# A change to a kernel

A Trainium2 kernel in Tile. Each change is traced through the code before it is run; then its result is given, and at the end why.

## The inputs

From the reference program:

~~~python
D_MODEL = 1024
BATCH = 1
SEQ = 512
DEPTH = 2
DA_HEADS = 4
DA_QK_DIM = 64
DA_V_DIM = 2 * DA_QK_DIM
RET_HEADS = 4
RET_QK_DIM = 64
RET_V_DIM = 64
RET_CHUNK = 128
SC_WIDTH = 256
SC_GROUPS = 4
CONV_W = 3
D_FF = 2816
REL_BUCKETS = 32
REL_MAX_DIST = 128
ROPE_THETA = 10000.0
Q_BLOCK = 128
EPS = 1e-6
N_BRANCH = 3
DA_QK_W = DA_HEADS * 2 * DA_QK_DIM
DA_V_W = DA_HEADS * DA_V_DIM
RET_QK_W = RET_HEADS * RET_QK_DIM
RET_V_W = RET_HEADS * RET_V_DIM
IN_SPLITS = (DA_QK_W, DA_QK_W, DA_V_W,
             RET_QK_W, RET_QK_W, RET_V_W, RET_V_W,
             SC_WIDTH, SC_WIDTH, SC_WIDTH,
             N_BRANCH * D_MODEL)
IN_WIDTH = 2 * DA_QK_W + DA_V_W + 2 * RET_QK_W + 2 * RET_V_W + 3 * SC_WIDTH + N_BRANCH * D_MODEL
kernel_name = "hybrid_gated_diffattn_retention_shortconv"
_drawn_inputs = setup_inputs
def setup_inputs(seed: int = 0) -> dict:
    key = jax.random.key(seed)
    ks = jax.random.split(key, 24)
    f32 = jnp.float32
    nrm = lambda k, shape, s: jax.random.normal(k, shape, f32) * s
    gain = lambda k, shape: 1.0 + 0.05 * jax.random.normal(k, shape, f32)
    return {
        "x": nrm(ks[0], (BATCH, SEQ, D_MODEL), 1.0),
        "rel_bias": nrm(ks[1], (REL_BUCKETS, DA_HEADS), 0.5),
        "norm_mix_g": gain(ks[2], (DEPTH, D_MODEL)),
        "w_in": nrm(ks[3], (DEPTH, D_MODEL, IN_WIDTH), D_MODEL ** -0.5),
        "b_gate": nrm(ks[4], (DEPTH, N_BRANCH * D_MODEL), 0.02),
        "da_q_norm_g": gain(ks[5], (DEPTH, DA_QK_DIM)),
        "da_k_norm_g": gain(ks[6], (DEPTH, DA_QK_DIM)),
        "da_lambda": nrm(ks[7], (DEPTH, 4, DA_QK_DIM), 0.1),
        "da_subln_g": gain(ks[8], (DEPTH, DA_V_DIM)),
        "ret_norm_g": gain(ks[9], (DEPTH, RET_V_DIM)),
        "sc_conv_w": nrm(ks[10], (DEPTH, CONV_W, SC_WIDTH), CONV_W ** -0.5),
        "sc_conv_b": nrm(ks[11], (DEPTH, SC_WIDTH), 0.02),
        "w_branch_da": nrm(ks[12], (DEPTH, DA_V_W, D_MODEL), DA_V_W ** -0.5),
        "w_branch_ret": nrm(ks[13], (DEPTH, RET_V_W, D_MODEL), RET_V_W ** -0.5),
        "w_branch_sc": nrm(ks[14], (DEPTH, SC_WIDTH, D_MODEL), SC_WIDTH ** -0.5),
        "w_out": nrm(ks[15], (DEPTH, D_MODEL, D_MODEL), 0.5 * D_MODEL ** -0.5),
        "norm_ffn_g": gain(ks[16], (DEPTH, D_MODEL)),
        "w_ffn_in": nrm(ks[17], (DEPTH, D_MODEL, 2 * D_FF), D_MODEL ** -0.5),
        "ffn_conv_w": nrm(ks[18], (DEPTH, CONV_W, D_FF), CONV_W ** -0.5),
        "ffn_conv_b": nrm(ks[19], (DEPTH, D_FF), 0.02),
        "w_ffn_out": nrm(ks[20], (DEPTH, D_FF, D_MODEL), 0.5 * D_FF ** -0.5),
    }
def setup_inputs(seed=0):
    import zlib
    import numpy as np
    out = dict(_drawn_inputs(seed))
    spreads = {}
    factors = {'b_gate': 8.0,
     'da_q_norm_g': 3.538,
     'da_k_norm_g': 3.935,
     'da_subln_g': 3.94,
     'ret_norm_g': 4.405,
     'sc_conv_b': 7.136,
     'ffn_conv_b': 7.273}
    for name, (base, spread) in spreads.items():
        noise = np.random.default_rng([zlib.crc32(name.encode()), seed]).standard_normal(out[name].shape)
        drawn = base * np.exp(spread * noise) if base else spread * noise
        out[name] = __import__('jax').numpy.asarray(drawn.astype(out[name].dtype))
    for name, factor in factors.items():
        out[name] = (out[name] * factor).astype(out[name].dtype)
    return out
~~~

## The kernel

This version passes the check below. Lines that stand in the diff are not repeated here, as marked.

~~~python
import math
from contextlib import ExitStack
import numpy as np
import concourse.bass as bass
import concourse.tile as tile
from concourse import mybir
from concourse.masks import make_identity
# ... lines 8 to 13 stand in the diff
PSUM = bass.MemoryType.PSUM
DRAM = bass.MemoryType.DRAM
P = 128
D = 1024
S = 512
DEPTH = 2
KT = D // P
ST = S // P
H = 4
DFF = 2816
FT = DFF // P
GROUPS = (8, 7, 7)
BUCKETS = 32
# ... lines 27 to 38 stand in the diff
    wp = ctx.enter_context(tc.tile_pool(name="wp", bufs=3))
    tp = ctx.enter_context(tc.tile_pool(name="tp", bufs=1))
    sp = ctx.enter_context(tc.tile_pool(name="sp", bufs=4))
    pm = ctx.enter_context(tc.tile_pool(name="pm", bufs=4, space=PSUM))
    pa = ctx.enter_context(tc.tile_pool(name="pa", bufs=4, space=PSUM))
    dr = ctx.enter_context(tc.tile_pool(name="dr", bufs=1, space=DRAM))
# ... lines 45 to 58 stand in the diff
        return pm.tile([P, S], F32, tag="main", name=name)
    def aux(name):
        return pa.tile([P, S], F32, tag="aux", name=name)
    def weights(src, name):
        n = src.shape[1]
        with tc.high_priority():
            raw = wp.tile([P, n], F32, tag="raw", name="raw_" + name, padded_shape=[P, D])
            nc.sync.dma_start(raw, src)
            hi = wp.tile([P, n], F32R, tag="hi", name="hi_" + name, padded_shape=[P, D])
            lo = wp.tile([P, n], F32R, tag="lo", name="lo_" + name, padded_shape=[P, D])
            A.copy(hi, raw)
            V.tensor_tensor(lo, raw, hi.bitcast(F32), ALU.subtract)
        return hi, lo
    def mm3(o, a, b, start, stop):
        T.matmul(o, a[0], b[0], start=start, stop=False)
        T.matmul(o, a[0], b[1], start=False, stop=False)
        T.matmul(o, a[1], b[0], start=False, stop=stop)
    def split(src, hi, lo, g=None):
        if g is None:
            A.copy(hi, src)
            V.tensor_tensor(lo, src, hi.bitcast(F32), ALU.subtract)
        else:
            A.activation(hi, src, AF.Copy, scale=g)
            V.scalar_tensor_tensor(lo, src, g, hi.bitcast(F32), ALU.mult, ALU.subtract)
        return hi, lo
    def split2(src, t, g=None):
        n = src.shape[-1]
        return split(src, t[:, 0, :n], t[:, 1, :n], g)
    ident = cp.tile([P, P], F32, name="ident")
# ... lines 88 to 95 stand in the diff
    pars = []
    for l in range(DEPTH):
        p_ = cp.tile([P, NPAR], F32, name=f"par{l}")
        nc.scalar.dma_start(p_, par[l])
# ... lines 100 to 106 stand in the diff
    rb = cp.tile([BUCKETS + 1, H], F32, name="rb")
    V.memset(rb[BUCKETS : BUCKETS + 1], -BIG)
    nc.scalar.dma_start(rb[:BUCKETS], relb)
    cuts = ((0, 512), (512, 640))
    oh = []
    for a, b in cuts:
        t = temp(f"oh{a}", b - a)[: BUCKETS + 1]
        nc.scalar.dma_start(t, onehot[:, a:b])
        oh.append(t)
    bias_t = cp.tile([P, H, S], F32, name="bias_t")
    for h in range(H):
        rbb = temp(f"rbb{h}", P)[: BUCKETS + 1]
        V.tensor_copy(rbb, rb[:, h : h + 1].broadcast_to([BUCKETS + 1, P]))
        skew = dr.tile([P * 640], F32, name=f"skew{h}")
        for (a, b), o in zip(cuts, oh):
            ps = aux(f"psb{h}_{a}")
            T.matmul(ps[:, : b - a], rbb, o, start=True, stop=True)
            line = temp(f"line{h}_{a}", b - a)
            V.tensor_copy(line, ps[:, : b - a])
            nc.scalar.dma_start(skew.rearrange("(p n) -> p n", n=640)[:, a:b], line)
        src = skew[127 : 127 + 639 * P].rearrange("(p n) -> p n", n=639)
        nc.scalar.dma_start(bias_t[:, h], src[:, :S])
# ... lines 129 to 134 stand in the diff
        ss = temp(f"ss{name}")
        for k in range(KT):
            g = pt[:, which + k : which + k + 1]
            hi = cp.tile([P, S], F32R, tag=f"xh{k}", name=f"xh{k}_{name}")
            lo = cp.tile([P, S], F32R, tag=f"xl{k}", name=f"xl{k}_{name}")
            xg.append(split(x[k], hi, lo, g))
            if k == 0:
                A.activation(ss, x[k], AF.Square)
            else:
                sq = temp(f"sq{k}{name}")
                A.activation(sq, x[k], AF.Square)
                V.tensor_tensor(ss, ss, sq, ALU.add)
        ps = aux(f"pss{name}")
        for st in range(ST):
            T.matmul(ps[:, st : st + 1], ss[:, st * P : (st + 1) * P], ones[:, 0:1], start=True, stop=True)
# ... lines 150 to 162 stand in the diff
        for k, xk in enumerate(xg):
            sl = slice(k * P, (k + 1) * P)
            mm3(ps, (w[0][:, sl], w[1][:, sl]), xk, k == 0, k == len(xg) - 1)
    def rms_cols(sq, n, scale, name):
        ms = small(n, f"ms{name}")
        V.tensor_reduce(ms, sq, AX.X, ALU.add)
# ... lines 169 to 175 stand in the diff
        for st in range(ST):
            T.transpose(ps[:, st * P : (st + 1) * P], src(st), ident)
        return ps
    def conv(dst, padt, wcol, bcol):
        A.activation(dst, padt[:, 2 : S + 2], AF.Identity, bias=bcol, scale=wcol(2))
        V.scalar_tensor_tensor(dst, padt[:, 1 : S + 1], wcol(1), dst, ALU.mult, ALU.add)
        V.scalar_tensor_tensor(dst, padt[:, 0:S], wcol(0), dst, ALU.mult, ALU.add)
    def layer(l):
        pt = pars[l]
        L = f"L{l}"
# ... lines 186 to 192 stand in the diff
        A.activation(ls, ls, AF.Exp)
        nlam = sp.tile([P, 1], F32, tag="nlam", name=f"nlam{L}", bufs=2)
        V.tensor_tensor(nlam, ls[:, 1:2], ls[:, 0:1], ALU.subtract)
        V.tensor_scalar(nlam, nlam, -lam_init, None, ALU.add)
        xg, r, rB = norm_x(l, G_MIX, f"m{L}")
        r2 = small(4, f"r2{L}")
        V.tensor_tensor(r2, r, r, ALU.mult)
        V.tensor_scalar(r2, r2, 1.0 / 64, None, ALU.mult)
        rh = small(4, f"rh{L}")
        V.tensor_scalar(rh, r, 0.5, None, ALU.mult)
        rqk = sp.tile([P, ST, 2, 2], F32, tag="rqk", name=f"rqk{L}", bufs=2)
# ... lines 204 to 221 stand in the diff
                            (hi[:, sl], lo[:, sl]),
                            k == 0,
                            k == KT - 1,
# ... lines 225 to 274 stand in the diff
                qs = slice(i * P, (i + 1) * P)
                z = small(2, f"z{nm}")
                e = []
# ... lines 278 to 310 stand in the diff
                po.rearrange("p (g d) -> p g d", d=P),
# ... lines 312 to 447 stand in the diff
            project(y, ps, w)
            V.scalar_tensor_tensor(x[e], ps, 0.5, x[e], ALU.mult, ALU.add)
        xg, r, rB = norm_x(l, G_FFN, f"f{L}")
        f0 = 0
        for grp, width in enumerate(GROUPS):
            act = []
            for fi in range(width):
                f = f0 + fi
                ps = main(f"pg{f}{L}")
                project(xg, ps, weights(wf[l, 2 * f], f"fg{L}{f}"))
                padt = pads[f % 2]
                V.tensor_tensor(padt[:, 2 : S + 2], ps, rB, ALU.mult)
                c = temp(f"c{f}{L}")
                wc = FF_W + 3 * f
                conv(c, padt, lambda t: pt[:, wc + t : wc + t + 1], pt[:, FF_B + f : FF_B + f + 1])
                th = temp(f"fth{f}{L}")
                A.activation(th, c, AF.Tanh, scale=0.5)
                V.scalar_tensor_tensor(c, th, 1.0, c, ALU.add, ALU.mult)
                ps = main(f"pu{f}{L}")
                project(xg, ps, weights(wf[l, 2 * f + 1], f"fu{L}{f}"))
# ... lines 468 to 479 stand in the diff
                ps = main(f"p2{grp}{d}{L}")
                project(act, ps, w)
                V.scalar_tensor_tensor(x[d], ps, 0.5, x[d], ALU.mult, ALU.add)
                if l == DEPTH - 1 and grp == len(GROUPS) - 1:
                    nc.sync.dma_start(out[:, d], x[d])
            f0 += width
    for l in range(DEPTH):
        layer(l)
def _consts():
    f = np.float32
    onehot = np.zeros((BUCKETS + 1, 640), f)
    half = BUCKETS // 2
    for n in range(640):
        dist = 511 - n
        if dist < 0:
            onehot[BUCKETS, n] = -1.0
            continue
        b = dist
        if dist >= half:
            b = half + int(math.log(dist / half) / math.log(MAX_DIST / half) * (BUCKETS - half))
            b = min(b, BUCKETS - 1)
        onehot[b, n] = -1.0
    inv = (f(10000.0) ** (-np.arange(32, dtype=f) / f(32))).astype(f)
    ang = (np.arange(S, dtype=f)[:, None] * inv[None, :]).astype(f).astype(np.float64)
    cs, sn = np.cos(ang), np.sin(ang)
    table = np.stack([np.concatenate([cs, cs], 1), np.concatenate([-sn, sn], 1)], 0).astype(f)
# ... lines 506 to 534 stand in the diff
    a["w2"] = cols(i["w_ffn_out"], KT)
    par = np.zeros((DEPTH, P, NPAR), np.float32)
    par[:, :, G_MIX : G_MIX + 8] = i["norm_mix_g"].reshape(DEPTH, KT, P).transpose(0, 2, 1)
    par[:, :, G_FFN : G_FFN + 8] = i["norm_ffn_g"].reshape(DEPTH, KT, P).transpose(0, 2, 1)
    par[:, :, B_GATE : B_GATE + 24] = i["b_gate"].reshape(DEPTH, 24, P).transpose(0, 2, 1)
    par[:, :, G_Q] = np.concatenate([i["da_q_norm_g"]] * 2, 1)
    par[:, :, G_K] = np.concatenate([i["da_k_norm_g"]] * 2, 1)
    par[:, :, G_SUB] = i["da_subln_g"]
    par[:, :, G_RET] = np.concatenate([i["ret_norm_g"]] * 2, 1)
    par[:, :, SC_W : SC_W + 6] = i["sc_conv_w"].reshape(DEPTH, 3, 2, P).transpose(0, 3, 2, 1).reshape(DEPTH, P, 6)
    par[:, :, SC_B : SC_B + 2] = i["sc_conv_b"].reshape(DEPTH, 2, P).transpose(0, 2, 1)
    par[:, :, FF_W : FF_W + 66] = i["ffn_conv_w"].reshape(DEPTH, 3, FT, P).transpose(0, 3, 2, 1).reshape(DEPTH, P, 66)
    par[:, :, FF_B : FF_B + 22] = i["ffn_conv_b"].reshape(DEPTH, FT, P).transpose(0, 2, 1)
    a["par"] = par
    a["lamp"] = C(i["da_lambda"])
# ... lines 550 to 556 stand in the diff
    arrays = _layout({k: np.asarray(v) for k, v in inputs.items()})
    nc = _bacc.Bacc("TRN2", target_bir_lowering=False, num_devices=1)
    maps, args = {}, []
    for name in _ORDER:
        a = arrays[name]
        maps[f"in_{name}"] = a
        args.append(nc.dram_tensor(f"in_{name}", a.shape, mybir.dt.from_np(a.dtype), kind="ExternalInput").ap())
    args.append(nc.dram_tensor("out_0", (P, KT, S), F32, kind="ExternalOutput").ap())
    with tile.TileContext(nc) as tc:
        trunk(tc, *args)
    r = _run(nc, [maps], core_ids=[0])
    got = r.results[0]["out_0"]
    return np.ascontiguousarray(got.transpose(1, 0, 2).reshape(D, S).T)[None]
~~~

## The check

Each version is built for the chip and then run in the instruction-level simulator with its race detector on. The run must end, and the outputs must be finite and agree with the reference within bounds. A version can fail by a data race, a semaphore race, a deadlock, NaN or inf, wrong values, a read of memory that it has not written, or a refusal by the build. The simulator fills memory that was never written with NaN and refuses most reads of bytes that still belong to an earlier tile. Tile gives a tile its slot at its first write; tiles of one tag take their slots in the order in which the code first writes them, while other ready work may be reordered; a deadlock over slots is found when the kernel is built.

## Change 1, to the kernel above

~~~diff
--- before.py
+++ after.py
@@ -8,6 +8,7 @@
 from concourse._compat import with_exitstack
 F32 = mybir.dt.float32
 F32R = mybir.dt.float32r
+I32 = mybir.dt.int32
 AF = mybir.ActivationFunctionType
 ALU = mybir.AluOpType
 AX = mybir.AxisListType
@@ -27,12 +28,13 @@
 MAX_DIST = 128
 EPS = 1e-6
 BIG = 1.0e30
-NCH = 5
 NTU = 30
+GAP = 4
+RATIO = 1.0
 G_MIX, G_FFN, B_GATE, G_Q, G_K, G_SUB, G_RET = 0, 8, 16, 40, 41, 42, 43
 SC_W, SC_B, FF_W, FF_B, NPAR = 44, 50, 52, 118, 140
 @with_exitstack
-def trunk(ctx, tc, xT, wn, wt, wb, wo, wf, w2, par, lamp, relb, onehot, mask, rope, gtab, out):
+def trunk(ctx, tc, xT, wr, wh, wt, wda, wret, wsc, wo, wf, w2, par, lamp, relb, onehot, mask, rope, gtab, out):
     nc = tc.nc
     V, A, G, T = nc.vector, nc.scalar, nc.gpsimd, nc.tensor
     cp = ctx.enter_context(tc.tile_pool(name="cp", bufs=1))
@@ -45,14 +47,24 @@
     def temp(name, w=S):
         return tp.tile([P, w], F32, tag="s", name=name, bufs=7, padded_shape=[P, S])
     def gslot(name):
-        return tp.tile([P, S], F32, tag="g", name=name, bufs=6)
-    def pair(tag, bufs):
-        def make(name, w=S):
-            return tp.tile([P, 2, w], F32R, tag=tag, name=name, bufs=bufs, padded_shape=[P, 2, S])
-        return make
-    pairN, pairO, pairA = pair("N", 4), pair("om", 8), pair("aT", 2)
-    def quad(name):
-        return tp.tile([P, 4, S], F32R, tag="Q", name=name, bufs=2)
+        return tp.tile([P, S], F32, tag="g", name=name, bufs=10)
+    def pairN(name):
+        return tp.tile([P, 2, S], F32R, tag="N", name=name, bufs=15)
+    def pairA(name, w=S):
+        return tp.tile([P, 2, w], F32R, tag="aT", name=name, bufs=2, padded_shape=[P, 2, S])
+    def wide(name, dt=F32R):
+        return tp.tile([P, ST, 256], dt, tag="N", name=name, bufs=15)
+    def run(steps):
+        for _ in steps:
+            pass
+    def weave(first, second, n):
+        due = 0.0
+        for _ in first:
+            due += n
+            while due >= 1.0:
+                next(second, None)
+                due -= 1.0
+        run(second)
     def small(n, name):
         return sp.tile([P, n], F32, tag=f"s{n}", name=name)
     def main(name):
@@ -88,8 +100,6 @@
     make_identity(nc, ident)
     ones = cp.tile([P, P], F32, name="ones")
     G.memset(ones, 1.0)
-    mhalf = cp.tile([P, 8], F32, name="mhalf")
-    G.memset(mhalf, -0.5)
     x = [cp.tile([P, S], F32, name=f"x{k}") for k in range(KT)]
     for k in range(KT):
         nc.scalar.dma_start(x[k], xT[:, k])
@@ -100,7 +110,7 @@
         pars.append(p_)
     rope_t = cp.tile([P, 2, ST, 64], F32, name="rope_t")
     nc.scalar.dma_start(rope_t, rope)
-    gtab_t = cp.tile([P, 4, ST, 2], F32, name="gtab_t")
+    gtab_t = cp.tile([P, ST, 8], F32, name="gtab_t")
     nc.scalar.dma_start(gtab_t, gtab)
     mask_t = cp.tile([P, P], F32, name="mask_t")
     nc.scalar.dma_start(mask_t, mask)
@@ -129,6 +139,14 @@
     pads = [cp.tile([P, S + 2], F32, name=f"pad{i}") for i in range(2)]
     for t in pads:
         G.memset(t[:, 0:2], 0.0)
+    def rsqrt(f, v, n, name):
+        t = small(n, f"nt{name}")
+        V.tensor_scalar(t.bitcast(I32), v.bitcast(I32), 1, None, ALU.logical_shift_right)
+        V.tensor_scalar(f.bitcast(I32), t.bitcast(I32), -1.0, float(0x5F3759DF), ALU.mult, ALU.add)
+        for _ in range(3):
+            V.scalar_tensor_tensor(t, f, -0.5, f, ALU.mult, ALU.mult)
+            V.tensor_tensor(t, t, v, ALU.mult)
+            V.scalar_tensor_tensor(f, t, 1.5, f, ALU.add, ALU.mult)
     def norm_x(l, which, name):
         pt = pars[l]
         xg = []
@@ -150,13 +168,13 @@
         ms = small(4, f"ms{name}")
         V.tensor_scalar(ms, ps[:, 0:4], 1.0 / D, EPS, ALU.mult, ALU.add)
         r = sp.tile([P, 4], F32, tag="r", name=f"r{name}", bufs=2)
-        G.tensor_tensor(r, ms, mhalf[:, 0:4], ALU.pow)
+        rsqrt(r, ms, 4, name)
         diag = temp(f"diag{name}")
         for st in range(ST):
             V.tensor_scalar(diag[:, st * P : (st + 1) * P], ident, r[:, st : st + 1], None, ALU.mult)
         pr = aux(f"pr{name}")
         T.matmul(pr, ones, diag, start=True, stop=True)
-        rB = sp.tile([P, S], F32, tag="rB", name=f"rB{name}", bufs=2)
+        rB = sp.tile([P, S], F32, tag="rB", name=f"rB{name}", bufs=1)
         A.copy(rB, pr)
         return xg, r, rB
     def project(xg, ps, w):
@@ -169,7 +187,7 @@
         s = scale if isinstance(scale, float) else scale
         V.tensor_scalar(ms, ms, s, EPS, ALU.mult, ALU.add)
         f = small(n, f"f{name}")
-        G.tensor_tensor(f, ms, mhalf[:, 0:n], ALU.pow)
+        rsqrt(f, ms, n, name)
         return f
     def transposes(src, name):
         ps = aux(name)
@@ -186,7 +204,7 @@
         lam_init = 0.8 - 0.6 * math.exp(-0.3 * l)
         lpt = temp(f"lam{L}", 256).rearrange("p (a d) -> p a d", d=64)
         nc.scalar.dma_start(lpt, lamp[l].partition_broadcast(P))
-        lp = small(128, f"lp{L}").rearrange("p (a d) -> p a d", a=2)
+        lp = temp(f"lp{L}", 128).rearrange("p (a d) -> p a d", a=2)
         V.tensor_tensor(lp, lpt[:, 0::2], lpt[:, 1::2], ALU.mult)
         ls = small(2, f"ls{L}")
         V.tensor_reduce(ls, lp, AX.X, ALU.add)
@@ -204,18 +222,17 @@
         rb_ = r.unsqueeze(2).broadcast_to([P, ST, 2])
         V.tensor_scalar(rqk[:, :, 0], rb_, -0.125, None, ALU.mult)
         V.tensor_scalar(rqk[:, :, 1], rb_, 1.0, None, ALU.mult)
-        rret = sp.tile([P, 4, ST, 2], F32, tag="rret", name=f"rret{L}", bufs=2)
-        for c in range(4):
-            V.tensor_tensor(rret[:, c], gtab_t[:, c], rb_, ALU.mult)
-        def natural(c, evacuate):
-            ps = [main(f"pn{c}{st}{L}") for st in range(ST)]
+        rret = sp.tile([P, ST, 8], F32, tag="rret", name=f"rret{L}", bufs=2)
+        V.tensor_tensor(rret, gtab_t, r.unsqueeze(2).broadcast_to([P, ST, 8]), ALU.mult)
+        def natural(src, w, name, evacuate):
+            ps = [main(f"pn{name}{st}")[:, :w] for st in range(ST)]
             for u in range(4):
-                hi, lo = weights(wn[l, c, u], f"n{L}{c}{u}")
+                hi, lo = weights(src[u], f"n{name}{u}")
                 for st in range(ST):
                     cols = slice(st * P, (st + 1) * P)
                     for j in range(2):
                         k = 2 * u + j
-                        sl = slice(j * S, (j + 1) * S)
+                        sl = slice(j * w, (j + 1) * w)
                         mm3(
                             ps[st],
                             (xg[k][0][:, cols], xg[k][1][:, cols]),
@@ -225,50 +242,64 @@
                         )
                     if u == 3:
                         evacuate(st, ps[st])
-        ret = []
+                yield
+        rr = []
+        g8 = lambda t: t.rearrange("p (g d) -> p g d", d=64)
+        def evacuate_rqk(st, ps):
+            pre = temp(f"pre{st}{L}")
+            V.tensor_tensor(g8(pre), g8(ps), rret[:, st].unsqueeze(2).broadcast_to([P, 8, 64]), ALU.mult)
+            t = gslot(f"rr{st}{L}")
+            tb = temp(f"tb{st}{L}")
+            cs = rope_t[:, 0, st].unsqueeze(1).broadcast_to([P, 8, 64])
+            sn = rope_t[:, 1, st].unsqueeze(1).broadcast_to([P, 8, 64])
+            V.tensor_tensor(g8(t), g8(pre), cs, ALU.mult)
+            V.tensor_tensor(g8(tb)[:, :, 0:32], g8(pre)[:, :, 32:64], sn[:, :, 0:32], ALU.mult)
+            V.tensor_tensor(g8(tb)[:, :, 32:64], g8(pre)[:, :, 0:32], sn[:, :, 32:64], ALU.mult)
+            V.tensor_tensor(t, t, tb, ALU.add)
+            rr.append(t)
+        run(natural(wr[l, 0], S, f"rqk{L}", evacuate_rqk))
+        rv = (wide(f"rvh{L}"), wide(f"rvl{L}"))
+        sg = wide(f"sg{L}", F32)
+        def evacuate_rvg(st, ps):
+            A.activation(sg[:, st], ps[:, 256:512], AF.Tanh, scale=rh[:, st : st + 1])
+            split(ps[:, 0:256], rv[0][:, st], rv[1][:, st], r[:, st : st + 1])
+            V.scalar_tensor_tensor(sg[:, st], sg[:, st], 1.0, ps[:, 256:512], ALU.add, ALU.mult)
+        run(natural(wr[l, 1], S, f"rvg{L}", evacuate_rvg))
+        qkv = [None] * H
         def head_chunk(h):
-            nat = tp.tile([P, ST, 256], F32, tag="N", name=f"nat{h}{L}", bufs=4)
+            nat = wide(f"nat{h}{L}", F32)
             v = pairN(f"v{h}{L}")
-            pre = temp(f"pre{h}{L}")
+            ms = small(16, f"msqk{h}{L}")
             def evacuate(st, ps):
                 nm = f"{h}{st}{L}"
                 sl = slice(st * P, (st + 1) * P)
+                A.copy(nat[:, st], ps[:, 0:256])
                 sq = temp(f"sq{nm}", 256)
                 A.activation(sq, ps[:, 0:256], AF.Square)
-                f = rms_cols(sq.rearrange("p (g d) -> p g d", d=64), 4, r2[:, st : st + 1], f"qk{nm}")
-                V.tensor_tensor(f, f, rqk[:, st].rearrange("p a b -> p (a b)"), ALU.mult)
-                V.tensor_tensor(
-                    nat[:, st].rearrange("p (g d) -> p g d", d=64),
-                    ps[:, 0:256].rearrange("p (g d) -> p g d", d=64),
-                    f.unsqueeze(2).broadcast_to([P, 4, 64]),
-                    ALU.mult,
-                )
                 split(ps[:, 256:384], v[:, 0, sl], v[:, 1, sl], r[:, st : st + 1])
-                V.tensor_tensor(
-                    pre[:, sl].rearrange("p (g d) -> p g d", d=64),
-                    ps[:, 384:512].rearrange("p (g d) -> p g d", d=64),
-                    rret[:, h, st].unsqueeze(2).broadcast_to([P, 2, 64]),
-                    ALU.mult,
-                )
-            natural(h, evacuate)
-            rr = gslot(f"rr{h}{L}")
-            tb = temp(f"tb{h}{L}")
-            v4 = lambda t: t.rearrange("p (s g d) -> p s g d", s=ST, d=64)
-            cs = rope_t[:, 0].unsqueeze(2).broadcast_to([P, ST, 2, 64])
-            sn = rope_t[:, 1].unsqueeze(2).broadcast_to([P, ST, 2, 64])
-            V.tensor_tensor(v4(rr), v4(pre), cs, ALU.mult)
-            V.tensor_tensor(v4(tb)[:, :, :, 0:32], v4(pre)[:, :, :, 32:64], sn[:, :, :, 0:32], ALU.mult)
-            V.tensor_tensor(v4(tb)[:, :, :, 32:64], v4(pre)[:, :, :, 0:32], sn[:, :, :, 32:64], ALU.mult)
-            V.tensor_tensor(rr, rr, tb, ALU.add)
-            ret.append(rr)
-            return nat, v
+                V.tensor_reduce(ms[:, 4 * st : 4 * st + 4], g8(sq), AX.X, ALU.add)
+            qkv[h] = nat, v
+            yield from natural(wh[l, h], 384, f"h{h}{L}", evacuate)
+            m4 = ms.rearrange("p (s g) -> p s g", g=4)
+            V.tensor_tensor(m4, m4, r2.unsqueeze(2).broadcast_to([P, ST, 4]), ALU.mult)
+            V.tensor_scalar(ms, ms, EPS, None, ALU.add)
+            f = small(16, f"fqk{h}{L}")
+            rsqrt(f, ms, 16, f"qk{h}{L}")
+            yield
+            V.tensor_tensor(f, f, rqk.rearrange("p s a b -> p (s a b)"), ALU.mult)
+            n4 = nat.rearrange("p s (g d) -> p (s g) d", d=64)
+            V.tensor_tensor(n4, n4, f.unsqueeze(2).broadcast_to([P, 16, 64]), ALU.mult)
         om = [None] * KT
-        def attention(h, nat, v):
-            qk = quad(f"qk{h}{L}")
+        def attention(h):
+            nat, v = qkv[h]
+            qk = []
             for n, gc in ((0, G_Q), (1, G_K)):
                 ps = transposes(lambda st: nat[:, st, n * P : (n + 1) * P], f"pt{n}{h}{L}")
-                split(ps, qk[:, 2 * n], qk[:, 2 * n + 1], pt[:, gc : gc + 1])
+                qk.append(split2(ps, pairN(f"qk{n}{h}{L}"), pt[:, gc : gc + 1]))
+            q, k = qk
+            yield
             po = aux(f"po{h}{L}")
+            zs = small(4, f"zs{h}{L}")
             for i in range(ST):
                 W = (i + 1) * P
                 nm = f"{h}{i}{L}"
@@ -278,33 +309,37 @@
                 for m in range(2):
                     rows = slice(m * 64, (m + 1) * 64)
                     pS = aux(f"pS{m}{nm}")
-                    mm3(
-                        pS[:, :W],
-                        (qk[rows, 0, qs], qk[rows, 1, qs]),
-                        (qk[rows, 2, :W], qk[rows, 3, :W]),
-                        True,
-                        True,
-                    )
+                    mm3(pS[:, :W], (q[0][rows, qs], q[1][rows, qs]), (k[0][rows, :W], k[1][rows, :W]), True, True)
                     s_ = temp(f"s{m}{nm}", W)
                     mn = small(1, f"mn{m}{nm}")
                     V.tensor_tensor_reduce(s_, pS[:, :W], bias_t[:, h, S - W : S], 1.0, 3.0e38, ALU.add, ALU.min, mn)
                     A.activation(s_, s_, AF.Exp, bias=mn, scale=-1.0, accum_out=z[:, m : m + 1])
                     e.append(s_)
-                V.reciprocal(z, z)
-                V.tensor_tensor(z[:, 1:2], z[:, 1:2], nlam, ALU.mult)
-                V.tensor_scalar(e[1], e[1], z[:, 1:2], None, ALU.mult)
-                V.scalar_tensor_tensor(e[0], e[0], z[:, 0:1], e[1], ALU.mult, ALU.add)
+                yield
+                c = small(2, f"c{nm}")
+                V.reciprocal(c, z)
+                V.tensor_copy(zs[:, i : i + 1], c[:, 0:1])
+                V.scalar_tensor_tensor(c[:, 1:2], c[:, 1:2], nlam, z[:, 0:1], ALU.mult, ALU.mult)
+                V.scalar_tensor_tensor(e[0], e[1], c[:, 1:2], e[0], ALU.mult, ALU.add)
                 pT = aux(f"pT{nm}")
                 for J in range(i + 1):
                     T.transpose(pT[:, J * P : (J + 1) * P], e[0][:, J * P : (J + 1) * P], ident)
                 ah, al = split2(pT[:, :W], pairA(f"aT{nm}"))
+                yield
                 for J in range(i + 1):
                     js = slice(J * P, (J + 1) * P)
                     mm3(po[:, qs], (ah[:, js], al[:, js]), (v[:, 0, js], v[:, 1, js]), J == 0, J == i)
             sq = temp(f"sqo{h}{L}")
             A.activation(sq, po, AF.Square)
-            f = rms_cols(sq.rearrange("p (g d) -> p g d", d=P), 4, 1.0 / P, f"o{h}{L}")
-            V.tensor_scalar(f, f, 1.0 - lam_init, None, ALU.mult)
+            ms = small(4, f"mso{h}{L}")
+            V.tensor_reduce(ms, sq.rearrange("p (g d) -> p g d", d=P), AX.X, ALU.add)
+            V.tensor_tensor(ms, ms, zs, ALU.mult)
+            V.tensor_tensor(ms, ms, zs, ALU.mult)
+            V.tensor_scalar(ms, ms, 1.0 / P, EPS, ALU.mult, ALU.add)
+            f = small(4, f"fo{h}{L}")
+            rsqrt(f, ms, 4, f"o{h}{L}")
+            yield
+            V.scalar_tensor_tensor(f, f, 1.0 - lam_init, zs, ALU.mult, ALU.mult)
             on = temp(f"on{h}{L}")
             V.tensor_tensor(
                 on.rearrange("p (g d) -> p g d", d=P),
@@ -312,136 +347,154 @@
                 f.unsqueeze(2).broadcast_to([P, 4, P]),
                 ALU.mult,
             )
+            yield
             ps = transposes(lambda st: on[:, st * P : (st + 1) * P], f"pto{h}{L}")
-            om[h] = split2(ps, pairO(f"om{h}{L}"), pt[:, G_SUB : G_SUB + 1])
-        c0 = head_chunk(0)
-        c1 = head_chunk(1)
-        attention(0, *c0)
-        c2 = head_chunk(2)
-        attention(1, *c1)
-        c3 = head_chunk(3)
-        attention(2, *c2)
-        rv = quad(f"rv{L}").rearrange("p (a b) s -> p a (b s)", a=2).rearrange("p a (s e) -> p a s e", s=ST)
-        sg = tp.tile([P, ST, 256], F32, tag="N", name=f"sg{L}", bufs=4)
-        def evacuate_ret(st, ps):
-            split(ps[:, 0:256], rv[:, 0, st], rv[:, 1, st], r[:, st : st + 1])
-            A.activation(sg[:, st], ps[:, 256:512], AF.Tanh, scale=rh[:, st : st + 1])
-            V.scalar_tensor_tensor(sg[:, st], sg[:, st], 1.0, ps[:, 256:512], ALU.add, ALU.mult)
-        natural(4, evacuate_ret)
-        attention(3, *c3)
-        for p in range(2):
-            kn = split2(ret[2 + p], pairN(f"kn{p}{L}"))
-            rT = quad(f"rT{p}{L}")
-            for n, c in ((0, p), (1, 2 + p)):
-                ps = transposes(lambda st: ret[c][:, st * P : (st + 1) * P], f"ptr{c}{L}")
-                split(ps, rT[:, 2 * n], rT[:, 2 * n + 1])
-            es = slice(p * P, (p + 1) * P)
-            pR = aux(f"pR{p}{L}")
-            for n in range(1, ST):
-                for m in range(n):
-                    ms_ = slice(m * P, (m + 1) * P)
-                    mm3(
-                        pR[:, (n - 1) * P : n * P],
-                        (kn[0][:, ms_], kn[1][:, ms_]),
-                        (rv[:, 0, m, es], rv[:, 1, m, es]),
-                        m == 0,
-                        m == n - 1,
+            om[h] = split2(ps, pairN(f"om{h}{L}"), pt[:, G_SUB : G_SUB + 1])
+        def retention():
+            kn = (wide(f"knh{L}"), wide(f"knl{L}"))
+            for st in range(ST):
+                split(rr[st][:, 256:512], kn[0][:, st], kn[1][:, st])
+            for p in range(2):
+                rT = []
+                for c in (p, 2 + p):
+                    ps = transposes(lambda st: rr[st][:, c * P : (c + 1) * P], f"ptr{c}{L}")
+                    rT.append(split2(ps, pairN(f"rT{c}{L}")))
+                rq, rk = rT
+                yield
+                es = slice(p * P, (p + 1) * P)
+                pR = aux(f"pR{p}{L}")
+                for n in range(1, ST):
+                    for m in range(n):
+                        ms_ = slice(m * P, (m + 1) * P)
+                        mm3(
+                            pR[:, (n - 1) * P : n * P],
+                            (kn[0][:, m, es], kn[1][:, m, es]),
+                            (rv[0][:, m, es], rv[1][:, m, es]),
+                            m == 0,
+                            m == n - 1,
+                        )
+                R = split2(pR[:, : 3 * P], pairA(f"R{p}{L}", 3 * P))
+                yield
+                po = aux(f"por{p}{L}")
+                for hh in range(2):
+                    h = 2 * p + hh
+                    rows = slice(hh * 64, (hh + 1) * 64)
+                    pS = aux(f"pS{h}{L}")
+                    for n in range(ST):
+                        ns = slice(n * P, (n + 1) * P)
+                        mm3(
+                            pS[:, ns],
+                            (rk[0][rows, ns], rk[1][rows, ns]),
+                            (rq[0][rows, ns], rq[1][rows, ns]),
+                            True,
+                            True,
+                        )
+                    d_ = temp(f"rd{h}{L}")
+                    V.tensor_tensor(
+                        d_.rearrange("p (n i) -> p n i", n=ST),
+                        pS.rearrange("p (n i) -> p n i", n=ST),
+                        mask_t.unsqueeze(1).broadcast_to([P, ST, P]),
+                        ALU.mult,
                     )
-            R = split2(pR[:, : 3 * P], pairA(f"R{p}{L}", 3 * P))
-            po = aux(f"por{p}{L}")
-            for hh in range(2):
-                h = 2 * p + hh
-                rows = slice(hh * 64, (hh + 1) * 64)
-                pS = aux(f"pS{h}{L}")
-                for n in range(ST):
-                    ns = slice(n * P, (n + 1) * P)
-                    mm3(
-                        pS[:, ns],
-                        (rT[rows, 2, ns], rT[rows, 3, ns]),
-                        (rT[rows, 0, ns], rT[rows, 1, ns]),
-                        True,
-                        True,
-                    )
-                d_ = temp(f"rd{h}{L}")
+                    PT = split2(d_, pairA(f"PT{h}{L}"))
+                    hs = slice(h * 64, (h + 1) * 64)
+                    yield
+                    for n in range(ST):
+                        ns = slice(n * P, (n + 1) * P)
+                        o = po[:, n * P + hh * 64 : n * P + (hh + 1) * 64]
+                        mm3(o, (PT[0][:, ns], PT[1][:, ns]), (rv[0][:, n, hs], rv[1][:, n, hs]), True, n == 0)
+                        if n:
+                            cs = slice((n - 1) * P + hh * 64, (n - 1) * P + (hh + 1) * 64)
+                            mm3(o, (rq[0][rows, ns], rq[1][rows, ns]), (R[0][rows, cs], R[1][rows, cs]), False, True)
+                pov = po.rearrange("p (g d) -> p g d", d=64)
+                sq = temp(f"sqr{p}{L}")
+                sqv = sq.rearrange("p (g d) -> p g d", d=64)
+                A.activation(sqv, pov, AF.Square)
+                f = rms_cols(sqv, 8, 1.0 / 64, f"r{p}{L}")
+                yield
+                fv = f.rearrange("p (n a) -> p n a", a=2)
+                V.tensor_tensor(fv, fv, rh.unsqueeze(2).broadcast_to([P, ST, 2]), ALU.mult)
+                on = temp(f"onr{p}{L}")
                 V.tensor_tensor(
-                    d_.rearrange("p (n i) -> p n i", n=ST),
-                    pS.rearrange("p (n i) -> p n i", n=ST),
-                    mask_t.unsqueeze(1).broadcast_to([P, ST, P]),
-                    ALU.mult,
+                    on.rearrange("p (g d) -> p g d", d=64), pov, f.unsqueeze(2).broadcast_to([P, 8, 64]), ALU.mult
                 )
-                PT = split2(d_, pairA(f"PT{h}{L}"))
-                hs = slice(h * 64, (h + 1) * 64)
-                for n in range(ST):
-                    ns = slice(n * P, (n + 1) * P)
-                    o = po[:, n * P + hh * 64 : n * P + (hh + 1) * 64]
-                    mm3(o, (PT[0][:, ns], PT[1][:, ns]), (rv[:, 0, n, hs], rv[:, 1, n, hs]), True, n == 0)
-                    if n:
-                        cs = slice((n - 1) * P + hh * 64, (n - 1) * P + (hh + 1) * 64)
-                        mm3(o, (rT[rows, 0, ns], rT[rows, 1, ns]), (R[0][rows, cs], R[1][rows, cs]), False, True)
-            pov = po.rearrange("p (g d) -> p g d", d=64)
-            sq = temp(f"sqr{p}{L}")
-            sqv = sq.rearrange("p (g d) -> p g d", d=64)
-            A.activation(sqv, pov, AF.Square)
-            f = rms_cols(sqv, 8, 1.0 / 64, f"r{p}{L}")
-            fv = f.rearrange("p (n a) -> p n a", a=2)
-            V.tensor_tensor(fv, fv, rh.unsqueeze(2).broadcast_to([P, ST, 2]), ALU.mult)
-            on = temp(f"onr{p}{L}")
-            V.tensor_tensor(
-                on.rearrange("p (g d) -> p g d", d=64), pov, f.unsqueeze(2).broadcast_to([P, 8, 64]), ALU.mult
-            )
-            onv = on.rearrange("p (n e) -> p n e", n=ST)
-            V.tensor_tensor(onv, onv, sg[:, :, es], ALU.mult)
-            ps = transposes(lambda st: on[:, st * P : (st + 1) * P], f"ptor{p}{L}")
-            om[4 + p] = split2(ps, pairO(f"omr{p}{L}"), pt[:, G_RET : G_RET + 1])
+                onv = on.rearrange("p (n e) -> p n e", n=ST)
+                V.tensor_tensor(onv, onv, sg[:, :, es], ALU.mult)
+                yield
+                ps = transposes(lambda st: on[:, st * P : (st + 1) * P], f"ptor{p}{L}")
+                om[4 + p] = split2(ps, pairN(f"omr{p}{L}"), pt[:, G_RET : G_RET + 1])
         def proj_T(u, name):
             w = weights(wt[l, u], f"t{L}{u}")
             ps = main(f"pt{name}")
             project(xg, ps, w)
             return ps
-        for j in range(2):
+        def shortconv(j):
             ev = []
             for b in (1, 2, 0):
-                e = temp(f"sc{b}{j}{L}")
+                if ev:
+                    yield
+                e = gslot(f"sc{b}{j}{L}")
                 V.tensor_tensor(e, proj_T(2 * b + j, f"sc{b}{j}{L}"), rB, ALU.mult)
                 ev.append(e)
             padt = pads[j]
             V.tensor_tensor(padt[:, 2 : S + 2], ev[0], ev[1], ALU.mult)
-            y = temp(f"scy{j}{L}")
+            y = gslot(f"scy{j}{L}")
             wc = SC_W + 3 * j
             conv(y, padt, lambda t: pt[:, wc + t : wc + t + 1], pt[:, SC_B + j : SC_B + j + 1])
             V.tensor_tensor(y, y, ev[2], ALU.mult)
-            om[6 + j] = split2(y, pairO(f"oms{j}{L}"))
+            om[6 + j] = split2(y, pairN(f"oms{j}{L}"))
         bh = small(24, f"bh{L}")
         V.tensor_scalar(bh, pt[:, B_GATE : B_GATE + 24], 0.5, None, ALU.mult)
-        def results(names):
-            out_ = [pairN(n) for n in names[:4]]
-            for n in range(4, len(names), 2):
-                q = quad(names[n])
-                out_ += [q[:, 0:2], q[:, 2:4]]
-            return out_
-        ys = None
+        def gate(b, d):
+            j = b * KT + d
+            t = gslot(f"gt{j}{L}")
+            V.tensor_tensor(t, proj_T(6 + j, f"g{j}{L}"), rB, ALU.mult)
+            A.activation(t, t, AF.Tanh, bias=bh[:, j : j + 1], scale=0.5)
+            return t
+        def branch(t, d, b, w, ks, mats):
+            ps = main(f"pb{d}{b}{L}")
+            for n, k in enumerate(ks):
+                sl = slice(k * P, (k + 1) * P)
+                mm3(ps, (w[0][:, sl], w[1][:, sl]), mats[n], n == 0, n == len(ks) - 1)
+            V.scalar_tensor_tensor(t, t, 1.0, ps, ALU.add, ALU.mult)
+        acc = [None] * KT
+        def side(b, src, mats):
+            for d in range(KT):
+                t = gate(b, d)
+                yield
+                if d % 2 == 0:
+                    w = weights(src[l, d // 2], f"b{b}{L}{d}")
+                branch(t, d, b, w, range(2 * (d % 2), 2 * (d % 2) + 2), mats())
+                if acc[d] is None:
+                    acc[d] = t
+                else:
+                    V.tensor_tensor(acc[d], acc[d], t, ALU.add)
+                yield
+        def chain():
+            yield from retention()
+            for h in range(H):
+                yield from attention(h)
+        def filler():
+            yield from head_chunk(0)
+            for j in range(2):
+                yield from shortconv(j)
+                yield
+            s2 = side(2, wsc, lambda: om[6:8])
+            s1 = side(1, wret, lambda: om[4:6])
+            for h in range(1, H):
+                for _ in range(GAP):
+                    next(s2, None)
+                    yield
+                yield from head_chunk(h)
+            yield from s2
+            yield from s1
+        weave(chain(), filler(), RATIO)
         y = []
         for d in range(KT):
-            gates = []
-            for b in range(3):
-                j = b * KT + d
-                t = gslot(f"gt{j}{L}")
-                V.tensor_tensor(t, proj_T(6 + j, f"g{j}{L}"), rB, ALU.mult)
-                A.activation(t, t, AF.Tanh, bias=bh[:, j : j + 1], scale=0.5)
-                gates.append(t)
-            w = weights(wb[l, d], f"b{L}{d}")
-            if d % 2 == 0 and d >= 4:
-                yq = quad(f"y{d}{L}")
-            yt = pairN(f"y{d}{L}") if d < 4 else yq[:, 2 * (d % 2) : 2 * (d % 2) + 2]
-            for b, ks in ((0, range(0, 4)), (1, range(4, 6)), (2, range(6, 8))):
-                ps = main(f"pb{d}{b}{L}")
-                for k in ks:
-                    sl = slice(k * P, (k + 1) * P)
-                    mm3(ps, (w[0][:, sl], w[1][:, sl]), om[k], k == ks[0], k == ks[-1])
-                V.scalar_tensor_tensor(gates[b], gates[b], 1.0, ps, ALU.add, ALU.mult)
-            V.tensor_tensor(gates[0], gates[0], gates[1], ALU.add)
-            V.tensor_tensor(gates[0], gates[0], gates[2], ALU.add)
-            y.append(split2(gates[0], yt))
+            t = gate(0, d)
+            branch(t, d, 0, weights(wda[l, d], f"bd{L}{d}"), range(4), om[0:4])
+            V.tensor_tensor(t, acc[d], t, ALU.add)
+            y.append(split2(t, pairN(f"y{d}{L}")))
         for e in range(KT):
             w = weights(wo[l, e], f"o{L}{e}")
             ps = main(f"po{e}{L}")
@@ -468,12 +521,7 @@
                 u = temp(f"u{f}{L}")
                 V.tensor_tensor(u, ps, rB, ALU.mult)
                 V.tensor_tensor(u, u, c, ALU.mult)
-                if grp == 1:
-                    if fi >= 4 and fi % 2 == 0:
-                        aq = quad(f"act{f}{L}")
-                    at = pairN(f"act{f}{L}") if fi < 4 else aq[:, 2 * (fi % 2) : 2 * (fi % 2) + 2]
-                else:
-                    at = pairO(f"act{f}{L}")
+                at = pairN(f"act{f}{L}")
                 act.append(split2(u, at))
             for d in range(KT):
                 w = weights(w2[l, d, :, f0 * P : (f0 + width) * P], f"w2{L}{grp}{d}")
@@ -506,29 +554,32 @@
     rope = np.ascontiguousarray(table.reshape(2, ST, P, 64).transpose(2, 0, 1, 3))
     mask = (np.arange(P)[None, :] >= np.arange(P)[:, None]).astype(f)
     pos = np.arange(S, dtype=np.float64)
-    gtab = np.zeros((P, 4, ST, 2), f)
+    gtab = np.zeros((P, ST, 4, 2), f)
     for c in range(4):
         for b in range(2):
             g = np.float64(np.log1p(-(2.0 ** (-5.0 - (2 * (c % 2) + b)))))
             col = np.exp(g * pos) if c < 2 else np.exp(-g * pos) / 8.0
-            gtab[:, c, :, b] = col.reshape(ST, P).T
-    return onehot, mask, rope, gtab
+            gtab[:, :, c, b] = col.reshape(ST, P).T
+    return onehot, mask, rope, gtab.reshape(P, ST, 8)
 def _layout(i):
     C = np.ascontiguousarray
     def cols(w, n):
         L, kk, _ = w.shape
         return C(w.reshape(L, kk // P, P, n, P).transpose(0, 3, 2, 1, 4)).reshape(L, n, P, kk)
     w_in = i["w_in"]
-    ret = [w_in[:, :, 1536 + c * P : 1536 + (c + 1) * P] for c in range(4)]
-    nat = []
-    for h in range(H):
-        nat += [w_in[:, :, o + h * P : o + (h + 1) * P] for o in (0, 512, 1024)] + [ret[h]]
-    nat = np.concatenate(nat + [w_in[:, :, 2048:2560]], 2)
+    nat = np.concatenate([w_in[:, :, o + h * P : o + (h + 1) * P] for h in range(H) for o in (0, 512, 1024)], 2)
+    def rows(w, n, width):
+        return C(w.reshape(DEPTH, 4, 2, P, n, width).transpose(0, 4, 1, 3, 2, 5)).reshape(DEPTH, n, 4, P, 2 * width)
+    def two(w):
+        return C(cols(w, KT).reshape(DEPTH, 4, 2, P, 256).transpose(0, 1, 3, 2, 4)).reshape(DEPTH, 4, P, 512)
     a = {}
     a["xT"] = C(i["x"][0].T.reshape(KT, P, S).transpose(1, 0, 2))
-    a["wn"] = C(nat.reshape(DEPTH, 4, 2, P, NCH, S).transpose(0, 4, 1, 3, 2, 5)).reshape(DEPTH, NCH, 4, P, 2 * S)
+    a["wr"] = rows(w_in[:, :, 1536:2560], 2, S)
+    a["wh"] = rows(nat, H, 384)
     a["wt"] = cols(w_in[:, :, 2560:], NTU)
-    a["wb"] = cols(np.concatenate([i["w_branch_da"], i["w_branch_ret"], i["w_branch_sc"]], 1), KT)
+    a["wda"] = cols(i["w_branch_da"], KT)
+    a["wret"] = two(i["w_branch_ret"])
+    a["wsc"] = two(i["w_branch_sc"])
     a["wo"] = cols(i["w_out"], KT)
     wf = i["w_ffn_in"].reshape(DEPTH, KT, P, 2, FT, P).transpose(0, 4, 3, 2, 1, 5)
     a["wf"] = C(wf).reshape(DEPTH, 2 * FT, P, KT * P)
@@ -550,7 +601,7 @@
     a["relb"] = C(i["rel_bias"])
     a["onehot"], a["mask"], a["rope"], a["gtab"] = _consts()
     return a
-_ORDER = ["xT", "wn", "wt", "wb", "wo", "wf", "w2", "par", "lamp", "relb", "onehot", "mask", "rope", "gtab"]
+_ORDER = ["xT", "wr", "wh", "wt", "wda", "wret", "wsc", "wo", "wf", "w2", "par", "lamp", "relb", "onehot", "mask", "rope", "gtab"]
 def kernel(**inputs):
     import concourse.bacc as _bacc
     from concourse.bass_utils import run_bass_kernel_spmd as _run
~~~

### Trace

1. The diff, hunk by hunk.
 - `I32`, `GAP`, `RATIO` and new input names appear; `NCH` goes.
 - Pool `tp`: tag g goes from 6 to 10 slots. Tags om and Q go. Tag N goes from 4 to 15 slots of 4096 B. `run` and `weave` are added.
 - `mhalf` goes; `gtab_t` becomes [P, ST, 8].
 - `rsqrt` (shift, magic constant, three Newton trips) replaces `G.tensor_tensor(..., ALU.pow)` in `norm_x` and `rms_cols`, with a new tile `nt` of `small(n)`. `rB` drops to one slot.
 - `lp` moves from `small(128)` to `temp`. `rret` is one multiply.
 - `natural` becomes a generator over `wr` or `wh`; the retention q/k and v/g chunks run first.
 - `head_chunk` batches its norm in s16 tiles; `attention` defers 1/z0 into `zs`, a `small(4)`.
 - `retention`, `shortconv`, `gate`, `branch` and `side` become steps, woven by `weave(chain(), filler(), RATIO)`.
 - The FFN's `act` uses `pairN`; the host layouts and `_ORDER` follow.

2. Space, in bytes per partition.
 - Pool cp: ident 512, ones 512, x 16384, par 1120, rope 2048, gtab 128, mask 512, rb 16, bias 8192, pads 4112, xh/xl 32768, which is 66304.
 - Pool wp: 3 tags × 3 × 4096 = 36864.
 - Pool tp: 14336 + 20480 + 61440 + 8192 = 104448.
 - Pool sp: rB 2048, r 32, rqk 128, rret 256, nlam 8, s1 16, s2 32, s4 64, s8 128, s16 256, s24 384, which is 3352.
 - The total is 210968. The Trainium skill's SBUF page gives about 208 KiB usable, 212992 B, so about 2 KB remains. Rounding the few tiny tiles up to 32 B costs only some hundreds of bytes, so it fits.

3. Is `rsqrt` right in value? The shift acts on raw bits. The second line computes magic − t; the Trainium skill's VectorE page says integer operands are converted and exact only below 2^24, so the seed is off by tens of units in about 1.6e9. That is a small relative error. Then t = −0.5f²v and f = (t + 1.5)f, the Newton step, three times. From a few percent, three steps reach fp32 accuracy. The inputs have EPS added and are positive.

4. Is the deferred normalisation right? `c` = 1/z, `zs[:, i]` = 1/z0, `c[:, 1:2]` = nlam·z0/z1, and `e[0]` = e0 + e1·nlam·z0/z1. Multiplied by 1/z0 this is the old mix. The mean square takes `zs` twice, and the final f takes it once. The exponent still subtracts the row's extreme, so z0 is at least 1. The algebra closes.

5. Is `qkv[0]` set before `attention(0)` unpacks it? `retention` yields 6 times per p, 12 in all. With RATIO 1.0, 12 filler steps have run by then. `head_chunk(0)` yields 4 + 1 and ends in filler step 6, so it is set. `om[4:6]` and `om[6:8]` are read through lambdas; `side(2)` starts at filler step 12, after both `shortconv` calls.

6. Slots of tag s4: `sp` has `bufs=4`, and `small` uses tag `s{n}`. The tiles in a layer's code order, up to the second `norm_x` (the FFN's), are `ms` and `nt` of the first `norm_x`, `r2`, `rh`, then per head `zs`, `mso`, `nto`, `fo`. Which are alive together at `attention(0)`'s `rsqrt`?
 - `rh` is last read in `retention` for p = 1, in `V.tensor_tensor(fv, fv, rh...)`, before `attention(0)`. It is free.
 - `zs0` is written at i = 0 and read by `V.scalar_tensor_tensor(f, f, 1.0 - lam_init, zs, ...)` after `rsqrt`. It is alive.
 - `mso0` is `v`, read in each Newton trip. It is alive.
 - `nto0` is written by the shift, read to make f, and rewritten in the trips. It is alive.
 - `r2` is read by every `head_chunk` in `V.tensor_tensor(m4, m4, r2...)`, the last being head 3.
 - `fo0` is first written by the second line of `rsqrt`, while `t` and `v` are both still needed.
 So `r2`, `zs0`, `mso0` and `nto0` hold all four slots, unless head 3 has already read `r2`.

7. Where does each stand in code order?
 - Chain: steps 1 to 12 end at the yields of `retention`; 13 ends at the q/k yield; 14 to 21 are the two yields for each of i = 0 to 3; step 22 contains `rsqrt(f, ms, 4, ...)`. Thus 21 filler steps precede `fo0`.
 - Filler: 1 to 5 are `head_chunk(0)`; 6 to 11 the two `shortconv` calls; 12 to 15 gaps; 16 to 20 `head_chunk(1)`; 21 to 24 gaps; 25 to 29 `head_chunk(2)`; 30 to 33 gaps; 34 to 38 `head_chunk(3)`.
 - Head 3's evacuation (u = 3) is in filler step 37; its read of `r2` follows in step 38.
 The last `r2` read stands far behind `fo0`.

8. Could the scheduler run head 3 ahead and free `r2`? Head 3 must first write `sq` (`temp`, tag s) and `nat3` (tag N) in `evacuate`, filler step 37. Within tag s, `on0` (chain step 23) is written earlier in code, and a tag's first writes keep code order. `on0` multiplies `po` by `f`, which is `fo0`. Likewise `om[0]` (tag N, chain step 24) stands before `nat3` and needs `on0`. The cycle is: `fo0` waits for `r2`'s slot; `r2` is released after head 3's `m4` multiply; that needs `sq3`; `sq3` comes after `on0`; `on0` needs `fo0`. High priority on weights does not touch tags s or N. The cycle closes with no way out.

9. Other tags, briefly. In s16, `ms`, `fqk` and `nt` need three of four slots. In s8, retention needs `ms`, `nt` and `f`, three of four. Tag s2 cycles short-lived `z` and `c`. In tag g, four `rr` tiles die in `retention` as the shortconv tiles come. Only s4 carries a long-lived tile beside four new ones.

10. Weighing: the arithmetic and space hold. The s4 cycle does not depend on timing, arises in layer 0, and is met when slots are assigned during the build, before any run. The forecast is a deadlock over slots of tag s4, with `fo` of head 0 waiting on `r2`.

Verdict before the run: it deadlocks (chance of passing: 5 in 100).

### Result

The version deadlocked.

~~~text
DeadlockException: Deadlock detected!
Tile fo0L0_1730 (needed by I-1733, InstTensorScalarPtr from kernel.py::145) is waiting for a slot of tag 's4' of pool 'sp' (bufs=4); all of that tag's slots are held by mso0L0_1725, nto0L0_1731, r2L0_270, zs0L0_1334.
Tile ptg20L0_2096 (needed by I-2097, InstMatmult from kernel.py::85) is waiting for a slot of tag 'main' of pool 'pm' (bufs=4); all of that tag's slots are held by pnh2L00_1848, pnh2L01_1849, pnh2L02_1850, pnh2L03_1851.
Tile hi_nh3L00_2262 (needed by I-2264, InstTensorCopy from kernel.py::81) is waiting for a slot of tag 'hi' of pool 'wp' (bufs=3); all of that tag's slots are held by hi_b2L04_2151, hi_tL026_2092, hi_tL027_2179.
Tile raw_nh3L03_2403 (needed by I-2404, InstDMACopy from kernel.py::78) is waiting for a slot of tag 'raw' of pool 'wp' (bufs=3); all of that tag's slots are held by raw_nh3L00_2260, raw_nh3L01_2314, raw_nh3L02_2363.
If the tiles on a line above must be live at the same time, raise bufs= for their tag or give some of them another tag.
  line 616, in kernel: with tile.TileContext(nc) as tc:
~~~

## Trying a fix

Steps 6 to 8 found it: `fo0L0` waits for one of s4's four slots, held by `mso0L0`, `nto0L0`, `r2L0` and `zs0L0`. The repair tried here takes a tile out of that set; `r2`, which outlives head 0, is the misplaced one, so it gets its own tag.

~~~diff
--- before.py
+++ after.py
@@ -214,5 +214,5 @@
         V.tensor_scalar(nlam, nlam, -lam_init, None, ALU.add)
         xg, r, rB = norm_x(l, G_MIX, f"m{L}")
-        r2 = small(4, f"r2{L}")
+        r2 = sp.tile([P, 4], F32, tag="r2", name=f"r2{L}", bufs=2)
         V.tensor_tensor(r2, r, r, ALU.mult)
         V.tensor_scalar(r2, r2, 1.0 / 64, None, ALU.mult)
~~~

With `r2` outside s4, `zs`, `mso`, `nto` and `fo` fit its four slots exactly, since `rh` is last read in chain step 12. The waits on main, hi and raw should clear with it. In code order N peaks near 12 of 15, g at 9 of 10, aT at 2 of 2. Two slots add 32 B, or 64 B when padded, against about 2 KB spare. The main risk left is a wrong value, so far unrun, in `rsqrt` or the new layouts. Chance of passing: 83 in 100.

The patched version passed the check.

The passing run confirms that the separate tag for `r2` lets `fo` of each head take a slot, that the waits on `main`, `hi` and `raw` cleared with it, and that the values agree in the simulator; the patched version was not run on a chip. It cures the fault and gives up no part of the change. Tag `s4` stays full in `attention`: one more tile there whose last reader cannot run before `fo` is written would bring the deadlock back.

## Why change 1 failed

The rule comes from the check's text: a tile gets its slot at its first write, and tiles of one tag are first written in code order. A tag whose slots are all held by tiles whose last access cannot run before that write therefore blocks for good.

The earlier kernel also kept `r2` in that tag, but its `G.tensor_tensor(..., ALU.pow)` needed no `nt` and there was no `zs`: `r2`, `rh`, `ms` and `f` made exactly four.

On a chip. The build stops while the instructions are being ordered, so no program exists and nothing reaches a chip.

The trace in hindsight. The forecast of a deadlock was right, and steps 6 to 8 decided it. The step counts recount: 21 filler steps before `fo0`, and head 3's `r2` read in step 38. The space total of 210968 B recounts too.

Step 9 is false in "Only s4 carries a long-lived tile beside four new ones": in tag N, `rvh`, `rvl` and `sg` stay alive through `retention` while `knh`, `knl` and two `rT` tiles are written; its 15 slots are what hold them.

The patched version keeps the `rsqrt` arithmetic and the deferred `zs`, so the conclusions of steps 3 and 4 hold in the simulator.

To carry over. When a change adds tiles to a shared tag by a helper (here `nt`) or directly (here `zs`), list the tiles alive at each first write in that tag, including a long-lived one such as `r2`, and follow its last reader through the other tags' first-write order.
